# A change to a kernel

A Trainium2 kernel in raw Bass. Each change is traced through the code before it is run; then its result is given, and at the end why.

## The inputs

From the reference program:

~~~python
D_MODEL = 1024
BATCH = 1
SEQ = 1024
DEPTH = 2
GLA_HEADS = 4
GLA_DK = 64
GLA_DV = 128
GLA_GATE_RANK = 16
GLA_TAU = 16.0
GLA_CHUNK = 64
MLA_HEADS = 4
MLA_NOPE = 128
MLA_ROPE = 64
MLA_V = 128
MLA_Q_RANK = 256
MLA_KV_RANK = 128
ROPE_THETA = 10000.0
ATTN_BLOCK = 128
D_GLA = GLA_HEADS * GLA_DV
D_MLA = MLA_HEADS * MLA_V
D_MIX = D_GLA + D_MLA
D_FF = 4 * D_MODEL
N_MOD = 6
RMS_EPS = 1e-6
IN_SIZES = (GLA_HEADS * GLA_DK, GLA_HEADS * GLA_DK, D_GLA, D_GLA, GLA_GATE_RANK,
            MLA_Q_RANK, MLA_KV_RANK, MLA_ROPE)
D_IN = sum(IN_SIZES)
DEPTH_2 = 1
HEAD_DIM = 64
D_ATTN = D_MODEL // 2
N_HEADS = D_ATTN // HEAD_DIM
DILATED_GROUPS = ((128, 1), (512, 4), (2048, 16))
N_GROUPS = len(DILATED_GROUPS)
N_QKV = 3 * N_GROUPS * N_HEADS * HEAD_DIM
D_HYENA = D_MODEL // 2
HYENA_ORDER = 2
FILTER_EMB = 33
FILTER_WIDTH = 64
DECAY_TARGET = 1e-2
FAST_DECAY_PCT = 0.3
SLOW_DECAY_PCT = 1.5
N_IN = N_QKV + D_ATTN + 3 * D_HYENA + D_HYENA + 2 * D_MODEL
LN_EPS = 1e-5
def setup_inputs(seed=0):
    out = dict(first_inputs(seed))
    for name, value in second_inputs(seed + 1).items():
        if name != "x":
            out[name + "_2"] = value
    return out
def setup_inputs(seed=0):
    import zlib
    import numpy as np
    out = dict(_drawn_inputs(seed))
    spreads = {}
    factors = {'gla_out_norm': 7.305,
     'q_a_norm': 8.0,
     'kv_a_norm': 8.0,
     'q_norm_nope': 8.0,
     'k_norm_nope': 8.0,
     'q_norm_rope': 8.0,
     'k_norm_rope': 8.0,
     'b_ada_2': 54.908,
     'b_in_2': 64.0,
     'conv_b_2': 64.0,
     'filt_freq_2': 13.216,
     'filt_bias_2': 25.211,
     'w_proj_attn_2': 10.452,
     'b_out_2': 64.0,
     'ln_b_2': 5.907,
     'filt_b2_2': 2.941,
     'filt_b3_2': 4.241}
    for name, (base, spread) in spreads.items():
        noise = np.random.default_rng([zlib.crc32(name.encode()), seed]).standard_normal(out[name].shape)
        drawn = base * np.exp(spread * noise) if base else spread * noise
        out[name] = __import__('jax').numpy.asarray(drawn.astype(out[name].dtype))
    for name, factor in factors.items():
        out[name] = (out[name] * factor).astype(out[name].dtype)
    return out
~~~

## The kernel

This version passes the check below. Parts that the changes do not touch are left out, as marked.

~~~python
import math
from contextlib import ExitStack
from dataclasses import dataclass
import numpy as np
import concourse.bass as bass
from concourse import mybir
from concourse.alu_op_type import AluOpType as ALU
F = mybir.dt.float32
R = mybir.dt.float32r
I32 = mybir.dt.int32
U8 = mybir.dt.uint8
ACT = mybir.ActivationFunctionType
AX = mybir.AxisListType
P = 128
HP = 64
S = 1024
HS = 512
# ... lines 18 to 25 left out
SCALE = float((128 + 64) ** -0.5)
# ... lines 27 to 60 left out
class Signal:
# ... lines 62 to 65 left out
    def next(self, *event, by=1):
        self.n += by
        self.at[event] = self.n
        return self.sem, by
# ... lines 70 to 72 left out
    def now(self):
        return self.sem, self.n
# ... lines 75 to 173 left out
def weight_plan():
# ... lines 175 to 185 left out
    plan += [(("win2", tile), project_at(p) if p != 1 else project_end(0, 1)) for p, tile in enumerate(PROJECTED)]
# ... lines 187 to 193 left out
def ada_plan():
    opening = [23, 25.6, 28, 38.0, 38.6, 50.8, 51.2, 67, 69.5, 72, 76.8, 79.2, 87, 89.1, 99.5, 102.0]
    q = [(0, 8 * (j % 2) + j // 2, FILTERS + at) for j, at in enumerate(opening)]
    free = [-1.0, 6.0] + [27.3 + 6.5 * i for i in range(7)] + [72 + 3.6 * i for i in range(6)] + [94.0, 97.0, 100.4]
    free += [120.7 + 6.4 * i for i in range(6)] + [156 + 3 * i for i in range(6)] + [173.5, 177.0]
    q += [(0, 16 + i, gla_at(0, 0) + at) for i, at in enumerate(free)]
# ... lines 200 to 206 left out
for _j, (_key, _at) in enumerate(WEIGHTS):
    TILE_OF.setdefault(_key, []).append(_j)
ADA = ada_plan()
def weight_places():
# ... lines 211 to 213 left out
    place, before, last = [], [], [None, None]
    n = 0
    for j, (key, _) in enumerate(WEIGHTS):
# ... lines 217 to 226 left out
class Memory:
    def __init__(self, nc, top):
        def sb(ctx, name, shape, dt=F):
            return ctx.enter_context(nc.sbuf_tensor(name, shape, dt))
        self.PS = top.enter_context(nc.psum_tensor("PS", [P, 8, HS], F))
        self.X = sb(top, "X", [P, 8, S])
        self.raw = sb(top, "raw", [P, 2, S])
        self.WH = sb(top, "WH", [P, 2, S], R)
# ... lines 235 to 243 stand in the diff
        self.mod1 = sb(top, "mod1", [P, 16])
        self.rstat = sb(top, "rstat", [P, 24])
        self.col = sb(top, "col", [P, 3])
        with ExitStack() as c:
            self.hst = sb(c, "hst", [P, S], R)
            self.wph = sb(c, "wph", [P, 2, 2, HS], R)
            self.wpl = sb(c, "wpl", [P, 2, 2, HS], R)
            with ExitStack() as c2:
                self.feat = sb(c2, "feat", [33, S])
                self.h12 = sb(c2, "h12", [P, HS])
                self.h3 = sb(c2, "h3", [P, S])
                self.fw1 = sb(c2, "fw1", [33, 64])
# ... lines 256 to 262 stand in the diff
            self.hh = sb(c, "hh", [P, 8, 2, HS], R)
            self.hl = sb(c, "hl", [P, 8, 2, HS], R)
            self.dec = sb(c, "dec", [P, 8, HS])
            self.ft = sb(c, "ft", [P, 4, HS])
            self.first = self.ft[:, 3, 0:P]
            self.fev = sb(c, "fev", [P, 2, HS])
            self.fso = sb(c, "fso", [P, 2, 2, HS])
            self.csig = self.fso[:, 1, :, :].rearrange("p a b -> p (a b)")
# ... lines 271 to 273 left out
        with ExitStack() as mix:
# ... lines 275 to 277 left out
            self.wol = [sb(mix, "wol0", [P, 4, S], R), sb(mix, "wol1", [P, 4, S], R)]
# ... lines 279 to 282 left out
            with ExitStack() as c:
                hi, lo = sb(c, "hi1", [P, 8, S], R), sb(c, "lo1", [P, 8, S], R)
# ... lines 285 to 293 left out
            with ExitStack() as c:
                self.wq = sb(c, "wq", [P, 2, 768])
                self.klow = sb(c, "klow", [P, S], R)
                self.wkv = self.VT[:, 6:8, :].rearrange("p a b -> p (a b)")
                self.qp = sb(c, "qp", [P, 2, S])
                self.khigh = sb(c, "khigh", [P, S], R)
# ... lines 300 to 302 left out
                self.qn = sb(c, "qn", [P, 2, S])
# ... lines 304 to 306 left out
                self.woh = sb(c, "woh", [P, 4, S], R)
                self.qs = [sb(c, "qs0", [P, S], R), self.wol[1][:, 2, :], self.wol[0][:, 0, :], self.wol[0][:, 1, :]]
            with ExitStack() as c:
                sb(c, "gap2", [P, 42, P * 2])
                self.wxh = sb(c, "wxh", [P, 3, S], R)
                self.wxl = sb(c, "wxl", [P, 3, S], R)
# ... lines 313 to 316 left out
        with ExitStack() as c:
            hi, lo = sb(c, "hi2", [P, 8, S], R), sb(c, "lo2", [P, 8, S], R)
# ... lines 319 to 328 left out
        self.X2 = sb(top, "X2", [P, 4, S])
        with ExitStack() as c:
            self.hi3 = sb(c, "hi3", [P, 8, S], R)
            self.lo3 = sb(c, "lo3", [P, 8, S], R)
            with ExitStack() as c2:
                self.lmean = sb(c2, "lmean", [P, S])
                self.lrs = sb(c2, "lrs", [P, S])
                self.ltmp = sb(c2, "ltmp", [P, 2, S])
            with ExitStack() as c2:
                self.qb0 = sb(c2, "qb0", [P, S])
                self.kb = [sb(c2, "kb0", [P, S + P]), sb(c2, "kb1", [P, S + P])]
                self.vb = sb(c2, "vb", [P, S + P])
                self.dvt = sb(c2, "dvt", [P, 2, 9, P])
                self.mst = sb(c2, "mst", [P, 2, 3, 8, 2])
                self.lst = sb(c2, "lst", [P, 2, 3, 8, 2])
                self.nst = sb(c2, "nst", [P, 2])
                self.gh = sb(c2, "gh", [P, 2, HS])
            with ExitStack() as c2:
                self.pad = sb(c2, "pad", [P, 2, S + 2])
        with ExitStack() as c:
# ... lines 349 to 353 left out
            self.zh = sb(c, "zh", [P, 8, HS], R)
            self.zl = sb(c, "zl", [P, 8, HS], R)
            self.low_in.append([self.cond, sb(c, "tl2", [P, S])])
        with ExitStack() as c:
            self.hi4 = sb(c, "hi4", [P, 8, S], R)
            self.lo4 = sb(c, "lo4", [P, 8, S], R)
            sb(c, "gap4", [P, 2, S])
            self.hi5 = sb(c, "hi5", [P, 4, S], R)
# ... lines 362 to 365 left out
def build(nc, D, out):
    Signal.every.clear()
    top = ExitStack()
    with top:
        m = Memory(nc, top)
        def signal(name):
            return Signal(top.enter_context(nc.semaphore(name)))
        PS, X, raw, WH, WL, QK, VT = m.PS, m.X, m.raw, m.WH, m.WL, m.QK, m.VT
        ident, ones, vecs, mod, mod1 = m.ident, m.ones, m.vecs, m.mod, m.mod1
# ... lines 375 to 377 left out
        def vc(name, i=0, rows=slice(0, P)):
            c = VCOLS[name] + i
            return vecs[rows, c:c + 1]
        def halves(ap):
            return ap.rearrange("p (a b) -> p a b", a=2)
        def by_block(ap, n=8):
            return ap.rearrange("p (n s) -> p n s", n=n)
# ... lines 385 to 390 stand in the diff
        ADA_DOT, ADA_OK = signal("ada_dotted"), signal("modulation_ready")
        COND_IN, COND_SG, COND = signal("cond_loaded"), signal("cond_sigmoid"), signal("cond_ready")
        COND2_IN = signal("cond2_loaded")
# ... lines 394 to 406 left out
        GL_PE, GL_ACT, GL_DVE = signal("gla_pe"), signal("gla_act"), signal("gla_dve")
# ... lines 408 to 410 left out
        AT_PE, AT_ACT, AT_DVE = signal("attend_pe"), signal("attend_act"), signal("attend_dve")
# ... lines 412 to 421 left out
        CB_IN = [signal("spectrum_loaded_0"), signal("spectrum_loaded_1")]
        R_IN = [signal("gates_loaded_0"), signal("gates_loaded_1")]
        MG_PE, MG_ACT, MG_DVE = signal("merge_pe"), signal("merge_act"), signal("merge_dve")
# ... lines 425 to 431 stand in the diff
        def spare_norm_pe(pe):
            yield FIRST_BLOCKS - 0.8
            spare_pe(pe, 4, 2)
# ... lines 435 to 471 left out
        def weights_sp(sp):
            for j, (key, _) in enumerate(WEIGHTS):
# ... lines 474 to 478 left out
                sp.dma_start(halves(to) if key[0] == "wout" else to, source(key)).then_inc(*W_RAW[j % 2].next(j, by=16))
                if is_table(j):
# ... lines 481 to 484 left out
                    sp.dma_start(to[:, :], src).then_inc(*W_RAW[j % 2].next(j, by=16))
# ... lines 486 to 493 left out
        def weights_dve(dve):
            for j in range(len(WEIGHTS)):
# ... lines 496 to 500 left out
                dve.tensor_tensor(low, raw[:, j % 2, :], high.bitcast(F), ALU.subtract).then_inc(*W_LO.next(j))
        def weight_tile(j, k=8):
            return tuple(w.rearrange("p (k m) -> p k m", k=k) for w in PLACES[PLACE[j]])
        def ada_pool(pool):
            for k, (w, j, at) in enumerate(ADA):
# ... lines 506 to 512 left out
                if k == 104:
                    pool.wait_ge(*ADA_DOT[103])
                    pool.dma_start(m.cond[:, :], D["c_2"].partition_broadcast(P)).then_inc(*COND2_IN.next(0, by=16))
# ... lines 516 to 520 left out
                pool.dma_start(m.adab[:, k % 2, :], src).then_inc(*ADA_IN[k % 2].next(k, by=16))
# ... lines 522 to 556 left out
        def gate_row_dve(dve, x):
            gate, ready, place, _, _, _ = gate_row(x)
            for hf in range(2):
# ... lines 560 to 563 left out
                for n in range(4):
                    dve.tensor_scalar(place[:, n * P:(n + 1) * P], ident, gate[:, 4 * hf + n:4 * hf + n + 1], None, ALU.mult).then_inc(
                        *GR_DVE.next("diagonal", x, hf))
        def gate_row_pe(pe, x):
            _, _, place, banks, _, _ = gate_row(x)
            for hf in range(2):
                yield gate_row_at(x) + 1.6 + 3.5 * hf
                pe.wait_ge(*GR_DVE["diagonal", x, hf])
                pe.matmul(bank[banks[hf]], ones[:, :], place, start=True, stop=True).then_inc(*GR_PE.next("row", x, hf))
# ... lines 573 to 579 left out
        def setup_sp(sp):
            yield 0.0
            sp.dma_start(m.feat[:, :], D["feat"]).then_inc(*FE_FIRST.next(0, by=16))
            sp.dma_start(m.fw1[:, :], D["fw1"]).then_inc(*FE_FIRST.next(0, by=16))
            sp.dma_start(vecs[:, :], D["vecs"]).then_inc(*VECS.next(0, by=16))
            sp.dma_start(m.cond[:, :], D["c"].partition_broadcast(P)).then_inc(*COND_IN.next(0, by=16))
# ... lines 586 to 593 stand in the diff
            sp.dma_start(m.lmask[:, :, :], D["lmask"]).then_inc(*LM_IN.next(0, by=16))
            for nt in range(8):
                sp.dma_start(m.dec[:, nt, :], D["decay"][nt]).then_inc(*DEC_IN.next(0, by=16))
            for i in range(7):
                sp.dma_start(X[:, i, :], D["xT"][i * P:(i + 1) * P, :]).then_inc(*X_IN.next(0, by=16))
            yield 88.0
            sp.wait_ge(*WPM["low", 1, 1])
            sp.dma_start(X[:, 7, :], D["xT"][7 * P:8 * P, :]).then_inc(*X_IN.next(7, by=16))
        def setup_pool(pool):
            yield 0.0
            pool.memset(m.ft[:, 0, :], 1.0).then_inc(*FE_POOL.next("ones"))
            pool.memset(m.first, 0.0).then_inc(*FE_POOL.next("none"))
            pool.memset(m.fso[:, 0, :, :], 0.0).then_inc(*FE_POOL.next("bias"))
        def feature_line(dve, x, b, i, k):
            dve.tensor_scalar(x, b, vc("fb", i), vc("ffreq"), ALU.add, ALU.mult).then_inc(*DVE_OWN.next())
# ... lines 609 to 612 left out
        def feature_angle(dve, event, x, k, r):
            dve.wait_ge(*FE_DVE.now())
            for n, c in enumerate((C1, C2)):
                dve.scalar_tensor_tensor(out=r, in0=k, scalar=-c, in1=r if n else x, op0=ALU.mult,
                                         op1=ALU.add).then_inc(*DVE_OWN.next())
                dve.wait_ge(*DVE_OWN.now())
            dve.tensor_scalar(r, r, PI, -PI, ALU.min, ALU.max).then_inc(*FE_DVE.next("angle", *event))
        def setup_dve(dve):
            yield 0.0
# ... lines 622 to 628 stand in the diff
                feature_line(dve, m.h12[:, :], bank[i], i, k[:, HALF[0]])
                feature_angle(dve, (i,), m.h12[:, :], k[:, HALF[0]], r[:, HALF[0]])
            for hf in range(2):
                yield 22.0 + 4.4 * hf
# ... lines 633 to 638 left out
            dve.wait_ge(*CONST[0])
            feature_low(dve, 1)
        def feature_low(dve, hf):
            rows, to = slice(64, P), slice(1 - hf + HS * hf, HS + HS * hf)
            dve.wait_ge(*FE_ACT["high", hf])
            dve.tensor_tensor(m.hst[rows, to], m.h3[rows, to], m.hst[rows, to].bitcast(F),
# ... lines 645 to 651 left out
        def setup_weights_dve(dve):
# ... lines 653 to 659 left out
            for cs in range(2):
                yield (21.5, 56.0)[cs]
                for o in range(2):
                    dve.wait_ge(*FE_ACT["weights", cs, o])
                    dve.tensor_tensor(m.wpl[:, cs, o, :], mixed(cs, o), m.wph[:, cs, o, :].bitcast(F),
                                      ALU.subtract).then_inc(*WPM.next("low", cs, o))
        def reduce_angle(dve, own, x, k, r, cosine):
# ... lines 667 to 672 left out
            for n, c in enumerate((C1, C2)):
# ... lines 674 to 677 left out
        def setup_act(act):
# ... lines 679 to 687 left out
            for hf in range(2):
# ... lines 689 to 698 left out
                if hf == 0:
                    act.activation(m.hst[:, 0:1], m.h3[:, 0:1], ACT.Copy, scale=0.0).then_inc(*FE_ACT.next("none"))
# ... lines 701 to 706 left out
        def setup_pe(pe):
# ... lines 708 to 710 left out
            pe.wait_ge(*FE_POOL["ones"])
# ... lines 712 to 723 left out
            spare_pe(pe, 5, 5, early)
            yield 20.5
            pe.wait_ge(*FE_ACT[1])
# ... lines 727 to 736 stand in the diff
            return bank[6 - 2 * (nt % 2) + o]
        def filters_pe(pe):
            for cs, nt, at in FILTER_TICKS:
                yield FILTERS + 12 + at + (2.2 if cs == 0 and nt > 2 else 0)
                par, n4 = nt // 4, nt % 4
                if cs == 0 and nt == 0:
                    pe.wait_ge(*W4_IN[0])
                    pe.wait_ge(*FE_ACT["middle"])
                    for o in range(2):
                        pe.matmul(filter_bank(0, o), m.first, m.w4[:, o, 0, :], start=False, stop=False)
# ... lines 747 to 749 left out
                for o in range(2):
# ... lines 751 to 755 left out
                    pe.matmul(filter_bank(nt, o), m.hst[:, tokens], m.wph[:, cs, o, :], start=nt + cs > 0, stop=False)
                    pe.matmul(filter_bank(nt, o), m.hst[:, tokens], m.wpl[:, cs, o, :], start=False, stop=True).then_inc(
                        *FI_PE.next(cs, nt, o))
        def filters_dve(dve):
            for cs, nt, at in FILTER_TICKS:
# ... lines 761 to 763 left out
                for o in range(2):
# ... lines 765 to 770 left out
                    dve.tensor_tensor(m.ft[:, s, :], filter_bank(nt, o), m.dec[:, nt, :], ALU.mult).then_inc(
# ... lines 772 to 774 left out
                dve.tensor_tensor(m.hl[:, nt, 0, :], m.ft[:, (2 * nt) % 4, :], m.hh[:, nt, 0, :].bitcast(F),
                                  ALU.subtract).then_inc(*FI_DVE.next("low", (cs, nt, 0)))
        def filters_pool(pool):
            for cs, nt, at in FILTER_TICKS:
                yield FILTERS + 12 + at + 3
                pool.wait_ge(*FI_ACT["high", (cs, nt, 1)])
                pool.tensor_tensor(m.hl[:, nt, 1, :], m.ft[:, (2 * nt + 1) % 4, :], m.hh[:, nt, 1, :].bitcast(F),
# ... lines 782 to 844 left out
        def filter_spectra_sp(sp):
            for cs in range(2):
                for mt in range(4):
                    yield filter_tick(cs, mt, 7) + 5
                    for o in range(2):
                        sp.wait_ge(*FI_DVE["sum", (cs, mt), o])
                        sp.dma_start(D["sp_c"][o, mt, :, cs], m.fso[:, o, :, :]).then_inc(
# ... lines 852 to 887 left out
        def first_norm_pe(pe):
            yield FIRST_SUMS
            for hf in range(2):
                pe.wait_ge(*SS_DVE[7, hf])
                pe.matmul(bank[4 + hf], ones[:, :], m.ssa[:, HALF[hf]], start=True, stop=True).then_inc(
                    *NO_PE.next("sums", 0, 0, hf))
        def first_norm_act(act):
# ... lines 895 to 898 left out
            for hf in range(2):
# ... lines 900 to 902 left out
                act.activation(y, bank[4 + hf], ACT.Ln, bias=t_eps, scale=1.0 / S).then_inc(*ACT_OWN.next())
                act.wait_ge(*ACT_OWN.now())
                act.activation(y, y, ACT.Exp, bias=0.0, scale=-0.5).then_inc(*ACT_OWN.next())
# ... lines 906 to 919 left out
        def first_norm_dve(dve):
# ... lines 921 to 938 left out
            for kind, i, at in steps:
# ... lines 940 to 949 left out
                for hf in range(1 if i else 2):
# ... lines 951 to 953 left out
                    dve.scalar_tensor_tensor(out=lo[:, i, cs], in0=zq[:, i % 4, cs], scalar=sh[:, i:i + 1],
                                             in1=hi[:, i, cs].bitcast(F), op0=ALU.add, op1=ALU.subtract).then_inc(
# ... lines 956 to 979 left out
        def half_norm_dve(dve, l, part):
# ... lines 981 to 985 left out
            for hf in range(2):
# ... lines 987 to 999 left out
                for i in range(9):
# ... lines 1001 to 1006 left out
                    if i:
# ... lines 1008 to 1010 left out
                        dve.scalar_tensor_tensor(out=lo[:, b, HALF[hf]], in0=zq[:, b % 4, HALF[hf]], scalar=sh[:, b:b + 1],
                                                 in1=hi[:, b, HALF[hf]].bitcast(F), op0=ALU.add, op1=ALU.subtract).then_inc(
# ... lines 1013 to 1015 left out
        def half_norm_act(act, l, part):
# ... lines 1017 to 1020 left out
            for hf in range(2):
# ... lines 1022 to 1025 left out
                act.activation(y, bank[4 + hf], ACT.Ln, bias=t_eps if l < 2 else t_ln_eps, scale=1.0 / S).then_inc(*ACT_OWN.next())
                act.wait_ge(*ACT_OWN.now())
                act.activation(y, y, ACT.Exp, bias=0.0, scale=-0.5).then_inc(*ACT_OWN.next())
# ... lines 1029 to 1130 left out
        def win_act(act, l):
            dests = {0: m.misc[:, :], 1: m.mkv[:, :], 2: m.mq[:, 0, :], 3: m.mq[:, 1, :],
                     4: QK[:, 0, :], 5: QK[:, 2, :], 6: QK[:, 1, :], 7: QK[:, 3, :]}
            for i, n in enumerate(WIN_ORDER):
                for hf in range(2):
# ... lines 1136 to 1149 left out
                    act.activation(to, bank[win_bank(i) + hf], ACT.Copy, scale=0.125 if n in (4, 5) else 1.0).then_inc(
# ... lines 1151 to 1160 left out
        def win_sp(sp, l):
            for i in range(8):
# ... lines 1163 to 1165 left out
                sp.dma_start(D["sp_x"][i], X[:, i, :]).then_inc(*X_SAVED.next(l, by=16))
        def rope_at(hf):
            return norm_at(0, 0) + 16.5 + 6 * hf
        def rope_sp(sp):
# ... lines 1170 to 1175 left out
            for hf in range(2):
                yield rope_at(hf) + 9
                for x in range(2):
                    sp.wait_ge(*RO_ACT[hf, x])
                    sp.dma_start(D["sp_rope"][x][:, HALF[hf]], m.rr[:, 2 * hf + x, :]).then_inc(*RO_OUT.next(hf, by=16))
        def rope_dve(dve):
            for hf in range(2):
# ... lines 1183 to 1189 left out
                dve.tensor_scalar(m.rang, m.rang, vc("invf"), None, ALU.mult).then_inc(*DVE_OWN.next())
# ... lines 1191 to 1232 left out
        def gla_sp(sp, l):
            yield win_at(l, 1)
            sp.wait_ge(*GL_POOL["gate rows", l])
            sp.dma_start(m.wg[64:80, :], D["w_gate_up"][l]).then_inc(*GL_WG.next(l, by=16))
# ... lines 1237 to 1284 left out
        def gla_decays_dve(dve, l):
            for pr in range(2):
                at = gla_at(l, pr)
                q, k = QK[:, 2 * pr, :], QK[:, 2 * pr + 1, :]
                for hf in range(2):
# ... lines 1290 to 1293 left out
                    dve.tensor_scalar(LA[:, HALF[hf]], bank[3 + hf], vc(f"b_gate{l}", pr), None, ALU.add).then_inc(
# ... lines 1295 to 1359 left out
        def gla_decays_act(act, l):
            for pr in range(2):
# ... lines 1362 to 1368 left out
                act.activation(E1, E1, ACT.Exp, bias=0.0, scale=-1.0).then_inc(*ACT_OWN.next())
# ... lines 1370 to 1376 left out
                act.activation(m.el[:, :].unsqueeze(2), by_block(BB)[:, :, P - 1:P], ACT.Exp, bias=0.0,
                               scale=1.0 / 16).then_inc(*GL_ACT.next("grown", l, pr))
                yield at + 15.3
                act.wait_ge(*GL_DVE["rest", l, pr])
                act.activation(DD, DD, ACT.Exp, bias=0.0, scale=1.0 / 16).then_inc(*GL_ACT.next("rest", l, pr))
# ... lines 1382 to 1389 left out
                for lv in range(7):
# ... lines 1391 to 1395 left out
                    act.activation(el_[:, :, :hs], dl[:, :, :hs], ACT.Exp, bias=0.0, scale=-1.0 / 16).then_inc(
# ... lines 1397 to 1443 left out
        def gla_outputs_pe(pe, l):
            for pr in range(2):
# ... lines 1446 to 1467 left out
                for u in range(4):
# ... lines 1469 to 1471 left out
                    pe.matmul(bank[2 if u % 2 else 7], ones[:, :], X[:, u % 2, HALF[0]], start=True, stop=True).then_inc(
# ... lines 1473 to 1522 left out
        def gla_spread_act(act, l):
            for pr in range(2):
                for u in range(4):
# ... lines 1526 to 1532 left out
                    act.activation(a1, a1, ACT.Exp, bias=0.0, scale=-1.0).then_inc(*ACT_OWN.next())
# ... lines 1534 to 1538 left out
        def gla_gates_act(act, l):
            for pr in range(2):
                for u in range(4):
# ... lines 1542 to 1544 left out
                    act.activation(a2, a2, ACT.Exp, bias=0.0).then_inc(*GL_ACT.next("gate", l, 4 * pr + u))
# ... lines 1546 to 1640 left out
        def mla_sp(sp, l):
            yield out_at(l, 1) + 18
            sp.wait_ge(*GL_PE["out", l, 1, 1, 1])
            sp.dma_start(m.wkv[:, :], D["w_kv_up"][l]).then_inc(*ML_WKV.next(l, by=16))
            yield mixer_at(l) - 0.5
            sp.wait_ge(*W_MM[TILE_OF["win", l, 3][0]])
            sp.dma_start(m.wq[:, :, :], D["w_q_up"][l]).then_inc(*ML_W.next(l, by=16))
            if l == 0:
                sp.wait_ge(*RO_OUT[1])
            for x in range(2):
                sp.dma_start(m.rope[:, x, :], D["sp_rope"][x]).then_inc(*ML_ROPE.next(l, by=16))
# ... lines 1652 to 1690 left out
        def mla_act(act, l, lane):
# ... lines 1692 to 1694 left out
            for u in units:
                yield u.at + (0 if u.kind in ("norm", "newton", *SPLITS) else 0.6 if u.kind == "values" and (u.head, u.hf) == (1, 0) else 1.8)
                if u.kind in ("norm", "newton"):
# ... lines 1698 to 1718 left out
                    act.activation(a1, PS[0:u.rows, b, :], ACT.Ln, bias=m.col[0:u.rows, 0:1], scale=1.0 / u.n).then_inc(
                        *ACT_OWN.next())
                    act.wait_ge(*ACT_OWN.now())
                    act.activation(a1, a1, ACT.Exp, bias=0.0, scale=-0.5).then_inc(*ML_ACT.next("rstd", l, lane, u.i))
# ... lines 1723 to 1725 left out
                elif u.kind == "project":
                    act.wait_ge(*ML_PE[l, lane, u.i])
                    head_left(act, l, u.head)
                    act.activation(u.dst[:, HALF[u.hf]], bank[b], ACT.Copy).then_inc(*ML_ACT.next("done", l, lane, u.i))
# ... lines 1730 to 1748 left out
        def mla_dve(dve, l, lane):
            units = mla_units(l)[0][lane]
            b = 3 + lane
# ... lines 1752 to 1757 stand in the diff
                        dve.wait_ge(*ML_ACT["again", l, lane, u.i])
                        dve.scalar_tensor_tensor(out=a2, in0=PS[0:u.rows, b, :], scalar=EPS * u.n, in1=a2, op0=ALU.add,
                                                 op1=ALU.mult).then_inc(*ML_DVE.next("read", l, lane, u.i))
                        dve.wait_ge(*ML_DVE.now())
                        dve.tensor_scalar(a2, a2, -0.5 / u.n, 1.5, ALU.mult, ALU.add).then_inc(*DVE_OWN.next())
# ... lines 1763 to 1767 left out
                    for d, x, g in zip(u.dst, u.src, u.gain):
# ... lines 1769 to 1771 left out
                elif u.kind == "rotate":
                    yield u.at + 1
                    x, to = u.src[0:u.rows, HALF[u.hf]], u.dst[0:u.rows, HALF[u.hf]]
# ... lines 1775 to 1780 left out
                elif u.kind == "split keys":
                    yield u.at + 1
                    dve.wait_ge(*unit_done(l, u.after))
                    for to in ROWS:
                        dve.wait_ge(*ML_ACT["high", l, lane, u.i, to.start])
                        step = dve.tensor_tensor(m.klow[to, HALF[u.hf]], m.misc[R64, HALF[u.hf]],
                                                 m.khigh[R64, HALF[u.hf]].bitcast(F), ALU.subtract)
                    step.then_inc(*ML_DVE.next("done", l, lane, u.i))
                elif u.kind == "split queries":
                    yield u.at + 1
                    dve.wait_ge(*unit_done(l, u.after))
                    for to, own, other in split_queries(u):
                        dve.wait_ge(*ML_ACT["high", l, lane, u.i, own.start])
                        step = dve.tensor_tensor(to[other, HALF[u.hf]], u.src[own, HALF[u.hf]],
                                                 to[own, HALF[u.hf]].bitcast(F), ALU.subtract)
# ... lines 1796 to 1803 left out
        def scores_of(qb):
            return PS[:, 5:7, :].rearrange("p a b -> p (a b)") if qb > 3 else bank[2]
        def probs_of(qb):
            return m.pb[:, 0:S] if qb > 3 else m.pb[:, S:]
        def attend_pe(pe, l, h, qb):
# ... lines 1809 to 1811 left out
            s, p = scores_of(qb), probs_of(qb)
            for k0 in range(0, w, HS):
# ... lines 1814 to 1822 left out
                            pe.wait_ge(*bank_left(l, lanes[lane][-1]))
                    else:
                        pe.wait_ge(*GL_ACT["spread", l, 7])
                n = min(HS, w - k0)
# ... lines 1827 to 1832 stand in the diff
                    mm = pe.matmul(s[:, k0:k0 + n], m.qs[h][:, qb * P:(qb + 1) * P], keys[:, k0:k0 + n], start=False,
                                   stop=keys is m.klow)
            mm.then_inc(*AT_PE.next("scores", l, h, qb))
            yield at + PAIR + (1.8 if large else 3.8 if (h, qb) == (3, 3) else 2.7)
            pe.wait_ge(*AT_DVE["probs", l, h, qb])
            for x in range(qb + 1):
                if large and x % 4 == 0:
                    if was and x:
                        pe.wait_ge(*AT_DVE["turned", l, *was])
# ... lines 1842 to 1846 left out
                mm = pe.transpose(PS[:, x // 4 if large else 2, (x % 4) * P:(x % 4 + 1) * P], p[:, x * P:(x + 1) * P],
                                  ident[:, :])
# ... lines 1849 to 1855 left out
            if large:
                pe.wait_ge(*AT_DVE["turned", l, h, qb])
                pe.wait_ge(*(AT_ACT["out", l, *was] if was else GL_ACT["spread", l, 7]))
            else:
                pe.wait_ge(*AT_DVE["turned", l, h, 7 - qb])
# ... lines 1861 to 1863 left out
            mm.then_inc(*AT_PE.next("out", l, h, qb))
        def attend_dve(dve, l, h, qb):
            at, w, large = pair_of(l, h, qb), (qb + 1) * P, qb > 3
            s, p = scores_of(qb), probs_of(qb)
# ... lines 1868 to 1880 stand in the diff
            dve.wait_ge(*DVE_OWN.now())
            dve.tensor_scalar(p[:, 0:w], p[:, 0:w], c2, None, ALU.mult).then_inc(*AT_DVE.next("probs", l, h, qb))
            if large:
                yield at + PAIR + 2.8
# ... lines 1885 to 1887 left out
                dve.tensor_copy(m.pT[:, 4:qb + 1, :], by_block(PS[:, 1, 0:(qb - 3) * P], qb - 3)).then_inc(
                    *AT_DVE.next("turned", l, h, qb))
        def attend_act(act, l, h, qb):
            at, w, large = pair_of(l, h, qb), (qb + 1) * P, qb > 3
            c0, c1 = (m.stat[:, 3 * qb + x:3 * qb + x + 1] for x in range(2))
            was = block_before(h, qb)
            yield at + (6.2 if large else 7.5)
# ... lines 1895 to 1901 stand in the diff
            act.wait_ge(*AT_PE["turned", l, h, qb, 0])
            if was:
                act.wait_ge(*AT_PE["out", l, *was])
            act.activation(m.pT[:, x0:x0 + n, :], by_block(PS[:, 0 if large else 2, 0:n * P], n), ACT.Copy).then_inc(
# ... lines 1906 to 1913 left out
        def wout_sp(sp, l):
# ... lines 1915 to 1917 left out
            for i in (4, 5, 6, 7):
                sp.dma_start(X[:, i, :], D["sp_x"][i]).then_inc(*XB_IN.next(l, by=16))
            yield unit_norm_at(l, 1)
            sp.wait_ge(*GL_PE["out", l, 1, 1, 1])
            for i in (2, 3):
                sp.dma_start(X[:, i, :], D["sp_x"][i]).then_inc(*XB_IN.next(l, by=16))
            yield unit_norm_at(l, 1) + 21
            sp.wait_ge(*GL_DVE["normed", l, 7])
            for i in (0, 1):
                sp.dma_start(X[:, i, :], D["sp_x"][i]).then_inc(*XB_IN.next(l, by=16))
# ... lines 1928 to 1935 left out
        def wout_product(pe, j, l, part, n, k, hf, b):
            wh, wl = (w.rearrange("p (n k m) -> p n k m", n=2, k=4) for w in PLACES[PLACE[j]])
            for y, (w, lo) in enumerate(((wh, 0), (wh, 1), (wl, 0))):
# ... lines 1939 to 1943 left out
        def wout_pe(pe, l):
            for n in range(8):
# ... lines 1946 to 1948 left out
                for x, (k, hf) in enumerate(order):
# ... lines 1950 to 2113 left out
        def shift_pe(pe):
            for hf in range(2):
# ... lines 2116 to 2120 left out
                pe.matmul(bank[6 + hf], ones[:, :], SHIFT_SUM[:, HALF[hf]], start=True, stop=True).then_inc(
                    *SH_PE.next("sum", hf))
        def shift_act(act):
            for hf in range(2):
# ... lines 2125 to 2127 left out
                act.activation(SHIFT[:, HALF[hf]], bank[6 + hf], ACT.Copy, scale=1.0 / S).then_inc(*SH_ACT.next("shift", hf))
# ... lines 2129 to 2193 left out
        def second_sp(sp):
            for i in range(8):
                yield SECOND + 0.2 * i
                sp.wait_ge(*UP_DVE["x", 1, 3, i])
                sp.dma_start(D["sp_x"][i], X[:, i, :]).then_inc(*X_SAVED.next(2, by=16))
        QB = [m.qb0[:, :], X2[:, 0, :]]
# ... lines 2200 to 2202 left out
        MB = [X[:, 3 + g, :] for g in range(3)]
        LB, DN = X[:, 6, :], X[:, 7, :]
# ... lines 2205 to 2221 left out
        def project_act(act):
            for p, tile in enumerate(PROJECTED):
# ... lines 2224 to 2227 left out
                for hf in range(2):
                    yield project_end(p, hf) + 0.1 + 0.2 * hf
                    act.wait_ge(*half_done(TILE_OF["win2", tile][0], hf))
                    if tile < 56:
# ... lines 2232 to 2237 left out
                        dst = (QB[u % 2], m.kb[u % 2][:, 64:64 + S], m.vb[:, 64:64 + S])[n]
# ... lines 2239 to 2245 left out
        def project_sp(sp):
            yield project_at(0) + 28
            sp.wait_ge(*NO_DVE["low", 2, 0, 7])
            sp.dma_start(DIST, D["dist"]).then_inc(*DI_IN.next(0, by=16))
# ... lines 2250 to 2352 left out
        def dilated_dve(dve):
# ... lines 2354 to 2359 left out
            for s in range(BLOCKS + 1):
                if s < BLOCKS:
# ... lines 2362 to 2382 left out
                    dve.tensor_reduce(mcol, SC[:, bk, :, 0:w], AX.X, ALU.max).then_inc(*DVE_OWN.next())
# ... lines 2384 to 2491 left out
        def dilated_spread_act(act):
            for u in range(12):
                g = u % 3
                for q in range(-1, 3 if g == 2 else 0):
                    if q == 0:
                        for x in range(3):
                            yield step_at(u, 9) + 2 + 0.3 * x
                            act.wait_ge(*DA_DVE["less", u, x])
                            act.activation(MB[x], MB[x], ACT.Exp, bias=0.0).then_inc(*DA_ACT.next("weight", u, x))
# ... lines 2501 to 2503 left out
                    dst = LB if q >= 0 else MB[g]
# ... lines 2505 to 2540 left out
        def rest_dve(dve):
            for n in range(20):
# ... lines 2543 to 2550 left out
                if 4 <= n < 16:
                    j = n - 4
                    pad = m.pad[:, n % 2, :]
                    dst = X[:, j, :] if j < 8 else X2[:, j - 8, :]
# ... lines 2555 to 2565 left out
                dst = Yb[:, n, :] if n < 4 else X2[:, n - 16, :]
                for hf in range(2):
# ... lines 2568 to 2576 left out
                    dve.tensor_tensor(dst[:, HALF[hf]], dst[:, HALF[hf]], gt, ALU.mult).then_inc(
# ... lines 2578 to 2687 left out
        def product_pool(pool):
            for o in range(2):
                for mt in range(4):
# ... lines 2691 to 2698 left out
                    pool.dma_start(m.cb[:, mt % 2], D["sp_c"][o, mt]).then_inc(*CB_IN[mt % 2].next(n, by=16))
# ... lines 2700 to 2810 left out
        def merge_sp(sp):
            for mt in range(8):
# ... lines 2813 to 2819 left out
                for x in range(2):
                    sp.dma_start(R_SLOT[mt % 2][:, x, :], D["sp_r"][8 * x + mt]).then_inc(*R_IN[mt % 2].next(mt, by=16))
# ... lines 2822 to 2889 left out
        def merged_dve(dve):
            for i in range(8):
# ... lines 2892 to 2896 left out
                dve.tensor_tensor(lo[:, i, :], X[:, i, :], hi[:, i, :].bitcast(F), ALU.subtract).then_inc(
                    *MG_DVE.next("low", 1, i))
        def wout2_sp(sp):
            for i in range(8):
# ... lines 2901 to 2905 left out
                sp.dma_start(X[:, i, :], D["sp_x"][i]).then_inc(*XB2_IN[i // 4].next(0, by=16))
# ... lines 2907 to 2931 left out
        def wout2_act(act):
            for n in range(8):
# ... lines 2934 to 2937 left out
                act.activation(X[:, n, :], X[:, n, :], ACT.Identity, bias=BIAS[:, n:n + 1], scale=ALPHA).then_inc(
# ... lines 2939 to 2941 left out
        def wout2_dve(dve):
# ... lines 2943 to 2947 left out
            dve.tensor_reduce(BIAS_SUM, BIAS, AX.X, ALU.add).then_inc(*FO_DVE.next("bias sum"))
# ... lines 2949 to 2975 left out
        def last_norm_pe(pe):
            for hf in range(2):
# ... lines 2978 to 2981 left out
                pe.matmul(bank[hf], ones[:, :], MERGED_SUM[:, HALF[hf]], start=True, stop=True).then_inc(
# ... lines 2983 to 2989 left out
        def last_norm_act(act):
            for hf in range(2):
                yield wout2_at(1) + 1.0 + 0.1 * hf
                act.wait_ge(*LS_PE["mean", hf])
                act.activation(MEAN[:, HALF[hf]], bank[hf], ACT.Copy, scale=1.0 / S).then_inc(*LS_ACT.next("mean", hf))
# ... lines 2995 to 3005 left out
            for hf in range(2):
# ... lines 3007 to 3012 left out
                act.activation(y, bank[2 + hf], ACT.Ln, bias=t_ln_eps, scale=1.0 / S).then_inc(*ACT_OWN.next())
                act.wait_ge(*ACT_OWN.now())
                act.activation(y, y, ACT.Exp, bias=0.0, scale=-0.5).then_inc(*ACT_OWN.next())
# ... lines 3016 to 3037 left out
        def final_dve(dve):
            for hf in range(2):
                for i in range(8):
# ... lines 3041 to 3045 left out
                    if hf and i in OUT_DVE:
                        dve.wait_ge(*FN_DVE[i, hf])
                        dve.tensor_scalar(x, x, vc("ln_g", i), vc("ln_b", i), ALU.mult, ALU.add).then_inc(
                            *FN_DVE.next("out", i, hf))
        def final_act(act):
            for hf in range(2):
                for i in range(8):
# ... lines 3053 to 3057 left out
                    act.activation(x, x, ACT.Identity, bias=vc("ln_b", i), scale=vc("ln_g", i)).then_inc(*FN_ACT.next(i, hf))
        def final_sp(sp):
            for hf in range(2):
                for i in range(8):
                    yield final_at(hf, i) + 1.8
                    sp.wait_ge(*(FN_DVE["out", i, hf] if hf and i in OUT_DVE else FN_ACT[i, hf]))
                    sp.dma_start(out[i * P:(i + 1) * P, HALF[hf]], X[:, i, HALF[hf]]).then_inc(*OUT.next(0, by=16))
# ... lines 3065 to 3109 left out
        block = top.enter_context(nc.Block())
# ... lines 3111 to 3115 left out
def two_parts(table):
    part, power = np.frexp(table)
    high = np.ldexp(np.round(part * 2048) / 2048, power)
    return np.stack([high, table - high]).astype(np.float32)
def constants():
    c = {}
    r = np.arange(P)
    c["ident"] = np.eye(P, dtype=np.float32)
    c["ones"] = np.ones((P, P), np.float32)
    c["onesbd"] = (r[:, None] // 64 == r[None, :] // 64).astype(np.float32)
    rot = np.zeros((P, P), np.float32)
    for b in (0, 64):
        for j in range(32):
# ... lines 3129 to 3135 stand in the diff
        s2 = 128 >> lv
        h = s2 // 2
        lm[:, lv, :] = (j // s2 == i // s2) & (j % s2 < h) & (i % s2 >= h)
    lm[:, 7, :] = j == i
    c["lmask"] = lm.astype(np.uint8)
    q, kk = r[:, None], np.arange(256)[None, :]
    rel = np.abs(kk - 64 - q).astype(np.float32)
    ok = np.abs(kk - 64 - q) <= 64
    dist = np.full((P, 4, 256), 1e30, np.float32)
    dist[:, 0] = np.where(ok, rel, 1e30)
    dist[:, 1] = np.where(ok & (kk >= 64), rel, 1e30)
    dist[:, 2] = np.where(ok & (kk < 192), rel, 1e30)
    dist[:, 3, :P] = np.where(q // 64 == i // 64, np.abs(q - i), 1e30)
# ... lines 3149 to 3157 left out
    f32 = np.float32
    t = np.linspace(0.0, 1.0, S, dtype=f32)
    w = (f32(2.0 * math.pi) * np.arange(S, dtype=f32) / f32(S)).astype(f32)
    f = np.linspace(1e-4, 15, 16, dtype=f32)
    fw = (f[:, None] * w[None, :]).astype(f32).astype(np.float64)
    c["feat"] = np.concatenate([t[None], np.cos(fw), -np.sin(fw)]).astype(f32)
    dl = np.linspace(math.log(1e-2) / 1.5, math.log(1e-2) / 0.3, 512, dtype=f32)
    dec = np.exp(-t[:, None].astype(np.float64) * np.abs(dl)[None, :]).astype(f32)
# ... lines 3166 to 3170 left out
def arrange(x):
    d = constants()
    vec = np.zeros((P, NVEC), np.float32)
# ... lines 3174 to 3182 left out
    for l in range(DEPTH):
# ... lines 3184 to 3188 left out
        put(f"qn{l}", x["q_norm_nope"][l])
        put(f"kn{l}", x["k_norm_nope"][l])
        put(f"qr{l}", np.concatenate([x["q_norm_rope"][l]] * 2))
# ... lines 3192 to 3215 left out
        win.append(tiles(np.concatenate([m, kv, q, gq, gk, gv, go], axis=1)))
# ... lines 3217 to 3241 left out
    arrays, D = {}, {}
# ... lines 3243 to 3245 left out
        D[name] = nc.dram_tensor(f"in_{name}", a.shape, mybir.dt.from_np(a.dtype), kind="ExternalInput").ap()
    for name, shape in SCRATCH.items():
        D[name] = nc.dram_tensor(name, shape, F, kind="Internal").ap()
# ... lines 3249 to 3252 left out
~~~

## The check

Each version is built for the chip and then run in the instruction-level simulator with its race detector on. The run must end, and the outputs must be finite and agree with the reference within bounds. A version can fail by a data race, a semaphore race, a deadlock, NaN or inf, wrong values, a read of memory that it has not written, or a refusal by the build. The simulator fills memory that was never written with NaN and refuses most reads of bytes that still belong to an earlier tile.

## Change 1, to the kernel above

~~~diff
--- before.py
+++ after.py
@@ -235,9 +235,10 @@
         self.WL = sb(top, "WL", [P, 2, S], R)
         self.adab = sb(top, "adab", [P, 2, S])
         self.vecs = sb(top, "vecs", [P, NVEC])
-        self.const = sb(top, "const", [P, 4, P])
-        self.ident, self.ones, self.onesbd, self.rotm = (self.const[:, i, :] for i in range(4))
-        self.negm = sb(top, "negm", [P, P])
+        self.const = sb(top, "const", [P, 4, P], R)
+        self.identr = self.const[:, 0, :]
+        self.ident, self.ones, self.onesbd, self.rotm = (self.const[:, i, :].bitcast(F) for i in range(4))
+        self.hides = sb(top, "hides", [P, P], R)
         self.lmask = sb(top, "lmask", [P, 8, P], U8)
         self.cond = sb(top, "cond", [P, S])
         self.mod = sb(top, "mod", [P, 120])
@@ -256,7 +257,7 @@
                 self.fw2 = sb(c2, "fw2", [P, 64])
                 self.fw3 = sb(c2, "fw3", [P, P])
                 self.fred = sb(c2, "fred", [P, 2, S])
-                sb(c2, "gap0", [P, S])
+                self.tables = sb(c2, "tables", [P, S])
                 sb(c2, "gap1", [P, 25, P * 2])
                 self.w4 = sb(c2, "w4", [P, 2, 2, HS])
                 self.wpm = sb(c2, "wpm", [P, 2, HS])
@@ -385,6 +386,7 @@
         PE_OWN, ACT_OWN, DVE_OWN, POOL_OWN = signal("pe_own"), signal("act_own"), signal("dve_own"), signal("pool_own")
         CONST, VECS = signal("const_loaded"), signal("vecs_loaded")
         COL = signal("eps_column_set")
+        QUERY_GAIN, TABLES = signal("query_gains_scaled"), signal("tables_rounded")
         W_RAW = [signal("weights_loaded_0"), signal("weights_loaded_1")]
         W_HI, W_LO, W_MM = signal("weights_high"), signal("weights_low"), signal("weights_multiplied")
         ADA_IN = [signal("ada_loaded_0"), signal("ada_loaded_1")]
@@ -425,7 +427,7 @@
         XB_IN, XB2_IN = signal("x_back"), [signal("x_back_2_0"), signal("x_back_2_1")]
         FO_ACT, FO_DVE = signal("wout2_act"), signal("wout2_dve")
         FN_ACT, FN_DVE, OUT = signal("final_act"), signal("final_dve"), signal("out_stored")
-        SPARE = m.const[:, :, :].rearrange("p a b -> p (a b)")
+        SPARE = m.const[:, :, :].rearrange("p a b -> p (a b)").bitcast(F)
         def spare_pe(pe, b, n, x=SPARE):
             for _ in range(n):
                 pe.matmul(bank[b], x[:, 0:P], x, start=True, stop=True)
@@ -586,8 +588,8 @@
             sp.dma_start(m.fw2[:, :], D["fw2"]).then_inc(*FE_IN.next(0, by=16))
             sp.dma_start(m.fw3[:, :], D["fw3"]).then_inc(*FE_IN.next(0, by=16))
             sp.dma_start(m.w4[:, :, :, :].rearrange("p a b c -> p (a b c)"), D["fw4"]).then_inc(*W4_IN.next(0, by=16))
-            for dst, name in ((ident, "ident"), (ones, "ones"), (m.onesbd, "onesbd"), (m.rotm, "rotm"), (m.negm, "negm")):
-                sp.dma_start(dst[:, :], D[name]).then_inc(*CONST.next(0, by=16))
+            for x, name in enumerate(("ident", "ones", "onesbd", "rotm", "hides")):
+                sp.dma_start(m.tables[:, x * P:(x + 1) * P], D[name]).then_inc(*CONST.next(0, by=16))
             sp.wait_ge(*FE_POOL["bias"])
             sp.dma_start(m.fso[0:1, 0, :, :], D["fbias"]).then_inc(*FBIAS_IN.next(0, by=16))
             yield 2.0
@@ -622,7 +624,13 @@
             dve.memset(t_ln_eps, LN_EPS)
             dve.memset(t_eps, EPS).then_inc(*COL.next(0))
             dve.wait_ge(*VECS[0])
+            for l in range(2):
+                for name in (f"qn{l}", f"qr{l}"):
+                    dve.tensor_scalar(vc(name), vc(name), -SCALE, None, ALU.mult).then_inc(*QUERY_GAIN.next(l, name))
             k, r = m.fred[:, 0, :], m.fred[:, 1, :]
+            dve.wait_ge(*CONST[0])
+            dve.tensor_copy(m.const[:, :, :].rearrange("p a b -> p (a b)"), m.tables[:, 0:HS])
+            dve.tensor_copy(m.hides[:, :], m.tables[:, HS:HS + P]).then_inc(*TABLES.next(0))
             for i in range(2):
                 yield 8.0 + 7 * i
                 dve.wait_ge(*FE_PE[i])
@@ -727,10 +735,10 @@
             for hf in range(2):
                 pe.matmul(bank[2 + hf], m.fw3[rows[hf], :], m.h12[rows[hf], :], start=True, stop=True).then_inc(
                     *FE_PE.next(2, hf))
-            pe.wait_ge(*CONST[0])
+            pe.wait_ge(*TABLES[0])
             pe.wait_ge(*FBIAS_IN[0])
             for o in range(2):
-                pe.matmul(filter_bank(0, o), m.const[:, 0, :], m.fso[:, 0, o, :], start=True, stop=False)
+                pe.matmul(filter_bank(0, o), ident, m.fso[:, 0, o, :], start=True, stop=False)
             spare_pe(pe, 5, 3, early)
         FILTER_TICKS = [(0, nt, 1.6 * nt - 6) for nt in range(8)] + [(1, nt, 1.6 * (24 + nt) + 2) for nt in range(8)]
         def filter_bank(nt, o):
@@ -1752,6 +1760,8 @@
             s1, s2 = SCRATCH[lane]
             for u in units:
                 a1, a2 = s1[0:u.rows, :], s2[0:u.rows, :]
+                if u.i == 0:
+                    dve.wait_ge(*QUERY_GAIN[l, f"qr{l}"])
                 if u.kind in ("norm", "newton"):
                     yield u.at + (4 if u.kind == "norm" else 5.4 if u.late else 4.5)
                     if u.kind == "newton":
@@ -1827,6 +1837,7 @@
                 pe.matmul(s[:, k0:k0 + n], m.qn[:, z, qb * P:(qb + 1) * P], m.kn[:, z, k0:k0 + n], start=True, stop=False)
             if large:
                 yield at + 2.2
+            pe.matmul(s[:, qb * P:w], m.identr, m.hides[:, :], start=False, stop=False)
             for keys in (m.khigh, m.klow):
                 for k0 in range(0, w, HS):
                     n = min(HS, w - k0)
@@ -1868,13 +1879,9 @@
             c0, c1, c2 = (m.stat[:, 3 * qb + x:3 * qb + x + 1] for x in range(3))
             yield at + (4.5 if large else 6.7)
             dve.wait_ge(*AT_PE["scores", l, h, qb])
-            dve.tensor_tensor(s[:, qb * P:w], s[:, qb * P:w], m.negm[:, :], ALU.add).then_inc(*DVE_OWN.next())
-            dve.wait_ge(*DVE_OWN.now())
             if h:
                 dve.wait_ge(*AT_ACT["exp", l, h - 1, qb])
-            dve.tensor_reduce(c0, s[:, 0:w], AX.X, ALU.max).then_inc(*DVE_OWN.next())
-            dve.wait_ge(*DVE_OWN.now())
-            dve.tensor_scalar(c0, c0, -SCALE, None, ALU.mult).then_inc(*AT_DVE.next("max", l, h, qb))
+            dve.tensor_reduce(c0, s[:, 0:w], AX.X, ALU.min).then_inc(*AT_DVE.next("max", l, h, qb))
             yield at + (6.65 if (h, qb) == (3, 4) else 7.6 if large else 8.4)
             dve.wait_ge(*AT_ACT["exp", l, h, qb])
             dve.reciprocal(c2, c1).then_inc(*DVE_OWN.next())
@@ -1895,7 +1902,7 @@
             act.wait_ge(*AT_DVE["max", l, h, qb])
             if was:
                 act.wait_ge(*AT_PE["turned", l, *was, was[1] // 4])
-            act.activation(probs_of(qb)[:, 0:w], scores_of(qb)[:, 0:w], ACT.Exp, bias=c0, scale=SCALE,
+            act.activation(probs_of(qb)[:, 0:w], scores_of(qb)[:, 0:w], ACT.Exp, bias=c0, scale=-1.0,
                            accum_out=c1).then_inc(*AT_ACT.next("exp", l, h, qb))
             yield at + PAIR + (2.5 if large else 3.1)
             n, x0 = min(qb + 1, 4), 0 if large else 8
@@ -3129,7 +3136,7 @@
             rot[b + j + 32, b + j] = -1.0
             rot[b + j, b + j + 32] = 1.0
     c["rotm"] = rot
-    c["negm"] = np.where(r[None, :] <= r[:, None], 0.0, -1e30).astype(np.float32)
+    c["hides"] = np.where(r[None, :] <= r[:, None], 0.0, 2.0 ** 100).astype(np.float32)
     lm = np.zeros((P, 8, P), np.float32)
     j, i = r[:, None], r[None, :]
     for lv in range(7):
~~~

### Trace

1. Hunks in order.
 - Memory: `const` becomes float32r with `identr` plus four F bitcast views; `negm` becomes `hides` (R, [P,P]).
 - `gap0` becomes `tables`, [P,S] F.
 - New semaphores `QUERY_GAIN` and `TABLES`.
 - `SPARE` is bitcast to F.
 - setup_sp: five DMAs land in `tables`.
 - setup_dve: four `vecs` columns are multiplied by -SCALE; two copies fill `const` and `hides`.
 - setup_pe: waits `TABLES`; the bias matmul uses `ident`.
 - mla_dve: one new wait for `u.i == 0`.
 - attend_pe: one mask matmul into `s[:, qb * P:w]`.
 - attend_dve: mask add and scaling removed, max becomes min.
 - attend_act: scale becomes -1.0.
 - constants: `hides` holds 0 or 2^100.

2. Space. `const` stays 2048 bytes per partition, `hides` 512 as `negm` was, `tables` 4096 as `gap0` was. There is no growth and no later address moves.

3. Who else owns the bytes of `tables`? Inside c2 the offsets are feat 4096, h12 2048, h3 4096, fw1 256, fw2 256, fw3 512, fred 8192, so `tables` starts at 19456; 640 columns end at 22016. When c2 closes, `hh` starts at the same base, 4096 bytes per nt, so these bytes are part of hh[:,4,1] and part of hh[:,5]. Can hh be written before the DVE copies have read `tables`? PE executes `pe.wait_ge(*TABLES[0])` before its filter matmuls. DVE forms `m.ft` from `filter_bank(nt, o)`, which those matmuls fill, and `hh` is the rounded part of `ft`. The chain copy, TABLES, PE, ft, hh orders them, although the individual filter waits are left out.

4. Load and copy. The loop writes x = 0: columns 0..127, x = 2: 256..383, x = 4: 512..639, each incrementing CONST by 16. `CONST[0]` holds the last count, 80, so the wait means all five have fully landed; the Trainium skill's DMA page warns that only the full count proves this. The copies read 0:512 and 512:640, all written. Their outputs are R tiles written as R by VectorE, so the float32r matmul operands have a rounding producer. Entries 0, ±1 and 2^100 have a one-bit mantissa and survive rounding.

5. Only the second copy increments TABLES. Does it cover the first? The Trainium skill's Vector page says the next op does not start until the pipe empties, with an early start for ops not held, and warns that this is no visibility fence for same-engine reads. Here the reader is PE behind the second copy's completion, and the queue is strict FIFO. The first copy writes 512 columns before the second's 128, so the second completes after it.

6. Does SP block DVE? The constant DMAs are issued before `sp.wait_ge(*FE_POOL["bias"])`, in the same segment as the vecs DMA. Pool's memsets need nothing. DVE waits CONST, then FE_PE; PE's early matmuls come before its TABLES wait. No cycle appears. DVE's later reads of `ident`, in gate_row_dve, come after waits that trace back to PE past TABLES.

7. Gains. `vc(qn)` and `vc(qr)` are one column each for l = 0, 1, scaled after `VECS[0]`. QUERY_GAIN counts qn0 1, qr0 2, qn1 3, qr1 4; the waits are for 2 and 4, both reached in setup. Rotation and the high/low split are linear, so both parts of the score carry -SCALE. SCALE is still defined.

8. The new wait sits before the first `yield` of its unit. When is it emitted? If unit 0 opens the lane and the scheduler primes each generator at the start, the wait could land before setup_dve's own increments, or look up an event not yet recorded. The scheduler and the numbering of `u.i` are left out. The printed lines do not establish priming before setup, so this remains an open doubt, and the largest one.

9. Mask matmul. Out[q,k] is the sum over r of ident[r,q]·hides[r,k] = hides[q,k]: 0 for k ≤ q, else 2^100. Zero times 2^100 is 0, so no NaN arises. Columns: qb = 0 gives 0:128 in bank 2; qb = 3 gives 384:512 in bank 2; qb = 4 gives 512:640 in bank 6; qb = 7 gives 896:1024 in bank 6. Each lies in one bank. The preceding qn matmuls with start=True cover 0:w and set those bits, so start=False adds, as the Trainium skill's PSUM page states for has_written. The khigh and klow products follow, and only the last increments, after the mask in PE order.

10. Softmax. s = -SCALE·score + mask. The minimum c0 equals minus the maximum scaled score; Exp(-s + c0) is score minus maximum, at most 1, and a masked column gives Exp near -1.3e30, which is 0. The diagonal is never masked, so the sum is at least 1. This matches the old form.

11. Removed waits. The two DVE_OWN pairs belonged to the removed add and scaling. The reduce now reads PSUM straight after `AT_PE["scores", ...]`, and its write of c0 still follows `AT_ACT["exp", l, h - 1, qb]`. AT_DVE still increments once as "max", which ACT awaits before using c0 as bias. The later reciprocal keeps its own DVE_OWN wait. The reduce has one PSUM input and an SBUF output, which is legal.

12. Remaining reads. SPARE and `ident` as F views hold the same exact 0, 1 and -1. The F matmul with `fso` has both operands F. The `early` operand, not SPARE, feeds the warm-up matmul printed at the TABLES wait.

13. Weighing: data flow, banks and arithmetic all agree. The riskiest new access is the reuse of `tables` bytes by `hh`, closed by `pe.wait_ge(*TABLES[0])`. The unresolved point is step 8, where an eager scheduler would make the wait hang or stop the build. The forecast is a pass, with that reservation.

Verdict before the run: it passes the check (chance of passing: 66 in 100).

### Result

The version deadlocked.

~~~text
DeadlockException: Deadlock detected!
simulate(): machine quiescent with 50 timeline(s) still parked — deadlock:
  core 0 I-1381: parked on SemWait { wait: SyncWait { sync_type: semaphore, id: 128, ant_name: Some("feat_act"), wait_mode: sem_ge_imm, wait_value: Some(1), wait_reg: None }, receive_overhead_ns: 29 }
  core 0 I-21428: parked on SemWait { wait: SyncWait { sync_type: semaphore, id: 107, ant_name: Some("query_gains_scaled"), wait_mode: sem_ge_imm, wait_value: Some(2), wait_reg: None }, receive_overhead_ns: 11 }
  core 0 I-28487: parked on SemWait { wait: SyncWait { sync_type: semaphore, id: 106, ant_name: Some("eps_column_set"), wait_mode: sem_ge_imm, wait_value: Some(1), wait_reg: None }, receive_overhead_ns: 8 }
[cut]
~~~

## Trying a fix

Step 8's doubt comes true: `query_gains_scaled` >= 2 is the l = 0 wait in `mla_dve`, parked ahead of the memset that raises `eps_column_set`, likely stalling ACT and PE's `feat_act`. Waiting inside `setup_dve`, after its gain writes, orders every later gain read.

~~~diff
--- before.py
+++ after.py
@@ -628,4 +628,5 @@
                 for name in (f"qn{l}", f"qr{l}"):
                     dve.tensor_scalar(vc(name), vc(name), -SCALE, None, ALU.mult).then_inc(*QUERY_GAIN.next(l, name))
+            dve.wait_ge(*QUERY_GAIN.now())
             k, r = m.fred[:, 0, :], m.fred[:, 1, :]
             dve.wait_ge(*CONST[0])
@@ -1761,6 +1762,4 @@
             for u in units:
                 a1, a2 = s1[0:u.rows, :], s2[0:u.rows, :]
-                if u.i == 0:
-                    dve.wait_ge(*QUERY_GAIN[l, f"qr{l}"])
                 if u.kind in ("norm", "newton"):
                     yield u.at + (4 if u.kind == "norm" else 5.4 if u.late else 4.5)
~~~

The wait for 4 now follows the four increments in the same segment of `setup_dve`, and nothing stands before the first `yield` of `mla_dve` that could park DVE. The four gain writes are complete before any later DVE instruction reads them. No bytes or counts change. The remaining risk is a fault that the early stop hid, in the rounded tables, the mask product or the left-out uses of the gains; the arithmetic of the trace makes that unlikely. Chance of passing: 87 in 100.

The patched version passed the check.

The run confirms that the deadlock goes once the wait follows its own increments; the patched version was not run on a chip. The patch cures the fault and keeps the whole change. It makes DVE wait in setup for all four gain writes, also those of l = 1, well before their printed use. That "every later gain read" is ordered holds for DVE; that no other engine reads the gains rests on left-out lines.

## Why change 1 failed

A generator runs to its first `yield` when it is first advanced, so a wait placed before that `yield` can be issued ahead of the time that it gives. How the scheduler first advances each generator is not printed; the parked wait for `eps_column_set`, which `setup_dve` raises before the gains, shows that the new wait stood ahead of setup in the DVE queue. Before the change, no DVE instruction in `mla_dve` stood ahead of its first printed `yield`. A chip would hang as well, since the DVE queue is in order.

The trace in hindsight. Step 8 found the place and left it as "an open doubt"; step 13 still forecast a pass. Step 8 assumed that the printed lines could not decide it, but their form does much: the times exist only as yielded values, so whatever orders the generators has to advance each one to its first `yield` to learn its time. `setup_sp`, `setup_dve` and `gla_sp` open with a `yield` before any instruction; the new wait broke that form.

Step 6, "No cycle appears", looked at setup's own waits and at later reads of `ident`, and did not put the new DVE wait ahead of them. Step 7 counted the values rightly, but "both reached in setup" took for granted that setup stands ahead of the wait in the queue.

Step 5 inferred completion of the first copy from widths and the FIFO queue. The patched version keeps both copies, with no wait between them, and passed the check.

To carry over. In a kernel of generators whose yielded value is a start time, check every wait added before its generator's first `yield`: it can enter the in-order queue ahead of its time, and it hangs if its increment depends, directly or through another engine, on an instruction that then stands behind it in that queue.
